# A change to a kernel

A Trainium2 kernel in Tile. Each change is traced through the code before it is run; then its result is given, and at the end why.

## The inputs

From the reference program:

~~~python
D_MODEL = 1024
BATCH = 1
SEQ = 1024
DEPTH = 1
GLA_HEADS = 4
GLA_HEAD_K = 64
GLA_HEAD_V = 128
GLA_DK = GLA_HEADS * GLA_HEAD_K
GLA_DV = GLA_HEADS * GLA_HEAD_V
GLA_GATE_RANK = 16
GLA_GATE_TAU = 16.0
GLA_CHUNK = 64
GLA_NORM_EPS = 1e-5
RWKV_HEADS = 8
RWKV_HEAD = 64
RWKV_DIM = RWKV_HEADS * RWKV_HEAD
RWKV_DECAY_RANK = 64
RWKV_ICLR_RANK = 64
RWKV_GATE_RANK = 128
RWKV_GN_EPS = 64e-5
ATT_HEADS = 8
ATT_HEAD = 64
ATT_DIM = ATT_HEADS * ATT_HEAD
DILATED_PATTERNS = ((128, 1), (512, 4), (2048, 16))
ATT_BLOCK = 128
N_BRANCH = 3
FFN_HIDDEN = -(-8 * D_MODEL // (3 * 256)) * 256
LN_EPS = 1e-5
DEEPNORM_ALPHA = (2 * DEPTH) ** 0.25
DEEPNORM_BETA = (8 * DEPTH) ** -0.25
GLA_WIDTHS = (GLA_DK, GLA_DK, GLA_DV, GLA_GATE_RANK, GLA_DV)
RWKV_WIDTHS = (RWKV_DIM, RWKV_DIM, RWKV_DIM, RWKV_DECAY_RANK, RWKV_ICLR_RANK, RWKV_GATE_RANK)
ATT_WIDTHS = (ATT_DIM, ATT_DIM, ATT_DIM)
RWKV_IN = sum(RWKV_WIDTHS)
D_IN = sum(GROUP_WIDTHS)
_first_inputs = setup_inputs
~~~

The reference program's inputs, by name, type and shape:

~~~text
x: float32 [1, 1024, 1024]
c: float32 [1, 1024]
w_ada: float32 [1, 1024, 6144]
b_ada: float32 [1, 6144]
w_in: float32 [1, 1024, 7952]
gla_w_alpha: float32 [1, 16, 256]
gla_b_alpha: float32 [1, 256]
gla_norm_g: float32 [1, 128]
rwkv_mu: float32 [1, 1792]
rwkv_w0: float32 [1, 512]
rwkv_w_up: float32 [1, 64, 512]
rwkv_a0: float32 [1, 512]
rwkv_a_up: float32 [1, 64, 512]
rwkv_g_up: float32 [1, 128, 512]
rwkv_k_k: float32 [1, 512]
rwkv_k_a: float32 [1, 512]
rwkv_r_k: float32 [1, 8, 64]
rwkv_gn_g: float32 [1, 512]
rwkv_gn_b: float32 [1, 512]
w_branch: float32 [1, 3, 512, 1024]
w_out: float32 [1, 1024, 1024]
ln1_g: float32 [1, 1024]
ln1_b: float32 [1, 1024]
ffn_w1: float32 [1, 1024, 5632]
ffn_w2: float32 [1, 2816, 1024]
ln2_g: float32 [1, 1024]
ln2_b: float32 [1, 1024]
~~~

## The kernel

This version passes the check below. Parts that the changes do not touch are left out, as marked.

~~~python
import math
from contextlib import ExitStack, contextmanager
import concourse.bass as bass
import concourse.tile as tile
from concourse import mybir
from concourse._compat import with_exitstack
from concourse.masks import make_identity
F32 = mybir.dt.float32
F32R = mybir.dt.float32r
I32 = mybir.dt.int32
AF = mybir.ActivationFunctionType
OP = mybir.AluOpType
PSUM = bass.MemoryType.PSUM
DRAM = bass.MemoryType.DRAM
P = 128
D = 1024
T = 1024
KT = D // P
NTT = T // P
HF = 512
CH = 64
NCH = T // CH
HID = 2816
NHB = HID // P
ALPHA = 2.0 ** 0.25
KAPPA = math.exp(-0.5)
LN2 = math.log(2.0)
HI = 100000
PF = (24, 24, 24, 29)
PIECES = ((0, 2), (2, 2), (4, 2), (6, 2))
MIX = (16, 3, 16, 8)
GATES_R, GATES_G, GATES_A = (4, 4, 5, 6), (0, 1), (0, 0, 0, 1)
G_Q, G_K, G_V, G_A, G_G = 0, 256, 512, 1024, 1040
R_0 = 1552
A_Q, A_K, A_V = 3344, 3856, 4368
GATE = 4880
@with_exitstack
def trunk(ctx: ExitStack, tc: tile.TileContext, a: dict, out: bass.AP, scratch: dict):
    nc = tc.nc
    PE, V, S, G = nc.tensor, nc.vector, nc.scalar, nc.gpsimd
    mm = PE.matmul
# ... lines 42 to 49 left out
    const = ctx.enter_context(tc.tile_pool(name="const", bufs=1))
    wpool = ctx.enter_context(tc.tile_pool(name="wpool", bufs=2))
    ident = const.tile([P, P], F32, name="ident")
    make_identity(nc, ident)
    bones = const.tile([P, P], F32, name="bones")
# ... lines 55 to 57 left out
    cen = const.tile([P, P], F32, name="cen")
    V.scalar_tensor_tensor(cen, bones, -1.0 / 64, ident, op0=OP.mult, op1=OP.add)
    ones = const.tile([P, P], F32, name="ones")
    V.memset(ones, 1.0)
    cst = const.tile([P, 8], F32, name="cst")
# ... lines 63 to 65 left out
    am_mask = const.tile([P, P], F32, name="am_mask")
    for q in range(2):
        r = slice(64 * q, 64 * q + 64)
        G.affine_select(out=am_mask[r, CH:P], in_=ones[r, 0:CH], pattern=[[1, CH]], compare_op=OP.is_ge,
                        fill=0.0, base=0, channel_multiplier=-1)
        G.affine_select(out=am_mask[r, 0:CH], in_=ones[r, 0:CH], pattern=[[1, CH]], compare_op=OP.is_gt,
                        fill=0.0, base=0, channel_multiplier=-1)
    col_of = {}
    cv = const.tile([P, P], F32, name="cv")
    def col(name, i=0):
        return cv[:, col_of[name] + i:col_of[name] + i + 1]
    dv = const.tile([P, 64], F32, name="dv")
    DV = {"omu": 0, "hw0": 14, "ha0": 18, "hka": 22, "omka": 26, "hng": 30}
    def dcol(name, i=0):
        return dv[:, DV[name] + i:DV[name] + i + 1]
    sh1 = const.tile([P, 8], F32, name="sh1")
    sc1 = const.tile([P, 8], F32, name="sc1")
    u2s = const.tile([P, 8], F32, name="u2s")
    u2b = const.tile([P, 8], F32, name="u2b")
    bada = const.tile([P, 48], F32, name="bada")
    def split(raw, hi, lo_):
        S.activation(hi, raw, AF.Copy)
        V.tensor_tensor(lo_, raw, hi.bitcast(F32), OP.subtract)
    def wblock(src, nk, pool=wpool):
        raw = pool.tile([P, nk, P], F32, name="wraw", tag="wraw")
        nc.sync.dma_start(raw, src.rearrange("(k p) c -> p k c", p=P))
        wh = pool.tile([P, nk, P], F32R, name="wh", tag="wh")
        wl = pool.tile([P, nk, P], F32R, name="wl", tag="wl")
# ... lines 94 to 102 left out
    def follow(marks, key):
        with ExitStack() as order:
            if key in marks:
                order.enter_context(tc.issue_after(marks[key]))
            yield
    first = {}
    last, dense_ins = [], []
    def dense(ps, wh, wl, uh, ul, nk, halves=(0, 1)):
        with ExitStack() as order:
            if len(last) > 3:
                order.enter_context(tc.issue_after(last[-1]))
            for k in range(nk):
                for w, u in ((wh, uh), (wh, ul), (wl, uh)):
                    for h in halves:
                        i = mm(ps[:, h * HF:(h + 1) * HF], w[:, k, :], u[k][h],
                               start=(k == 0 and w is wh and u is uh), stop=(k == nk - 1 and w is wl))
                        dense_ins.append(i.ins)
        last.append(i.ins)
    uctx = ExitStack()
    upool = uctx.enter_context(tc.tile_pool(name="upool", bufs=1))
    uh = [[upool.tile([P, HF], F32R, name=f"uh{k}{h}") for h in range(2)] for k in range(KT)]
    ul = [[upool.tile([P, HF], F32R, name=f"ul{k}{h}") for h in range(2)] for k in range(KT)]
    def ada(pool, col0, n, bufs):
        acc = None
        for k in range(KT):
            wt = pool.tile([P, n], F32, name="wada", bufs=bufs)
            nc.sync.dma_start(wt, w_ada[k * P:(k + 1) * P, col0:col0 + n])
            new = pool.tile([P, n], F32, name="acc" if k < KT - 1 else "sum", bufs=2 if k < KT - 1 else 2)
            if acc is None:
                V.tensor_scalar(new, wt, csil[:, k:k + 1], None, op0=OP.mult)
            else:
                V.scalar_tensor_tensor(new, wt, csil[:, k:k + 1], acc, op0=OP.mult, op1=OP.add)
            acc = new
        return acc
    def bcast(src, off, n):
        return bass.AP(tensor=src.tensor, offset=src.offset + off, ap=[[0, P], [1, n]])
    def half(h):
        return slice(h * HF, (h + 1) * HF)
    mix_ctx = ExitStack()
    gpool = uctx.enter_context(tc.tile_pool(name="gpool", bufs=2))
    psd = mix_ctx.enter_context(tc.tile_pool(name="psd", bufs=2, space=PSUM))
    def proj(c0, pool=None, psum=None, up=HI):
        with tc.high_priority(offset=up):
            wh, wl = wblock(w_in[:, c0:c0 + P], KT, pool or wpool)
        with tc.high_priority(offset=-HI - 64 * len(last)):
            ps = (psum or psd).tile([P, T], F32, name="psd", tag="psd")
            dense(ps, wh, wl, uh, ul, KT)
        return ps
    def shifted(blk, dst, **kw):
        ps = proj(R_0 + blk * P, **kw)
        with tc.high_priority(offset=HI):
            S.activation(dst, ps, AF.Identity, scale=dcol("omu", blk))
            V.scalar_tensor_tensor(dst[:, 1:T], ps[:, 0:T - 1], col("rwkv_mu", blk), dst[:, 1:T],
                                   op0=OP.mult, op1=OP.add)
    csil = const.tile([P, 8], F32, name="csil")
    with tc.tile_pool(name="p0", bufs=1) as p0, tc.tile_pool(name="ps0", bufs=2, space=PSUM) as ps0, \
            tc.tile_pool(name="ps1", bufs=1, space=PSUM) as ps1:
        rows = p0.tile([P, P], F32, name="rows")
        crow = p0.tile([56, P], F32, name="crow")
        at = 0
# ... lines 163 to 175 left out
        def load(k0, n):
            wq = p0.tile([P, KT, 2, 256], F32, name="wq", bufs=3)[:, :, :, 0:n * P]
            for k in range(0, KT, 4):
                for i in range(2):
                    nc.sync.dma_start(wq[:, k:k + 4, i, :], w_ada[
                        k * P:(k + 4) * P, i * D + k0 * P:i * D + (k0 + n) * P].rearrange("(k p) c -> p k c", p=P))
            xq = p0.tile([P, NTT, 256], F32, name="xq", bufs=3)[:, :, 0:n * P]
            nc.sync.dma_start(xq, x[:, k0 * P:(k0 + n) * P].rearrange("(t p) c -> p t c", p=P))
            return wq, xq
        with tc.high_priority(offset=3 * HI):
            ahead = [load(*PIECES[0])]
            pt = ps0.tile([P, 56], F32, name="pt", tag="t")
            PE.transpose(pt, crow, ident[0:56, 0:56])
            cth = const.tile([P, 8], F32, name="cth")
# ... lines 190 to 197 left out
        def modulation(j):
            wq, acc = ahead[j][0], None
            n = PIECES[j][1]
            for k in range(KT):
                new = p0.tile([P, 2, 256], F32, name="acc", bufs=3)[:, :, 0:n * P]
# ... lines 203 to 210 left out
        def finish(j, acc):
            k0, n = PIECES[j]
            pc = ps0.tile([P, 2, 2], F32, name="pc", tag="t")
            for i in range(2):
                for k in range(n):
                    mm(pc[:, i, k:k + 1], acc[:, i, k * P:(k + 1) * P], ones[:, 0:1], start=True, stop=True)
            V.tensor_tensor(sh1[:, k0:k0 + n], pc[:, 0, 0:n], bada[:, k0:k0 + n], OP.add)
            i = V.scalar_tensor_tensor(sc1[:, k0:k0 + n], pc[:, 1, 0:n], 1.0, bada[:, k0 + 8:k0 + 8 + n],
                                       op0=OP.add, op1=OP.add)
            first.setdefault("m", i.ins)
        def modulate(j):
            k0, n = PIECES[j]
            for k in range(k0, k0 + n):
                for h in range(2):
                    px = ps0.tile([P, 4, P], F32, name="px", tag="t")
                    for t in range(4):
                        PE.transpose(px[:, t, :], ahead[j][1][:, 4 * h + t, (k - k0) * P:(k - k0 + 1) * P], ident)
                    u = p0.tile([P, HF], F32, name="u", bufs=3)
# ... lines 229 to 249 left out
        pt = ps0.tile([P, P], F32, name="pt", tag="t")
# ... lines 251 to 260 left out
        with tc.high_priority(offset=HI):
            k0 = gpool.tile([P, T], F32, name="k0", tag="gate")
            shifted(4, k0, pool=p0, psum=ps1, up=2 * HI)
    psm = mix_ctx.enter_context(tc.tile_pool(name="psm", bufs=1, space=PSUM, reuse_waits="tile"))
    psc = mix_ctx.enter_context(tc.tile_pool(name="psc", bufs=2, space=PSUM, reuse_waits="tile"))
    psy = mix_ctx.enter_context(tc.tile_pool(name="psy", bufs=1, space=PSUM, reuse_waits="tile"))
    mixc_ctx = ExitStack()
    mixc = mixc_ctx.enter_context(tc.tile_pool(name="mixc", bufs=1, reuse_waits="tile"))
    reset = mixc.tile([P, NCH, CH], F32, name="reset")
# ... lines 270 to 273 left out
    def gate(count):
        for _ in range(min(count, len(gates))):
            g = gates.pop(0)
            ps = proj(GATE + g * P)
            th = gpool.tile([P, T], F32, name="gate", tag="gate")
            S.activation(th, ps, AF.Tanh, scale=0.5)
            nc.scalar.dma_start(scratch["gate"][g * P:(g + 1) * P, :], th)
    def rwkv():
        with ExitStack() as rc:
            t4 = rc.enter_context(tc.tile_pool(name="rw4", bufs=6, reuse_waits="tile"))
            bkp = rc.enter_context(tc.tile_pool(name="rwb", bufs=1, reuse_waits="tile"))
            early = rc.enter_context(tc.tile_pool(name="rw0", bufs=1, reuse_waits="tile"))
            two = rc.enter_context(tc.tile_pool(name="rw2", bufs=1, reuse_waits="tile"))
            one = rc.enter_context(tc.tile_pool(name="rw1", bufs=1, reuse_waits="tile"))
            tmp = rc.enter_context(tc.tile_pool(name="rwt", bufs=1, reuse_waits="tile"))
            ups = early.tile([P, RWKV], F32, name="ups")
            nc.scalar.dma_start(ups[0:64], a["rwkv_w_up"].rearrange("o k n -> (o k) n"))
            nc.scalar.dma_start(ups[64:128], a["rwkv_a_up"].rearrange("o k n -> (o k) n"))
            gup = one.tile([P, RWKV], F32, name="gup")
            nc.scalar.dma_start(gup, a["rwkv_g_up"].rearrange("o k n -> (o k) n"))
            lo = early.tile([P, T], F32, name="lo")
            shifted(12, lo, up=2 * HI)
            S.activation(lo[0:64], lo[0:64], AF.Tanh)
            glo = one.tile([P, T], F32, name="glo")
# ... lines 298 to 302 left out
    RWKV = 512
    def prep(hp, two, bkp, t4, ups, lo):
        cs = slice(hp * P, (hp + 1) * P)
        def t4t(name):
            return t4.tile([P, T], F32, name=name, tag="t")
        def v3(t):
            return t.rearrange("p (c t) -> p c t", t=CH)
        sg = t4t("sg")
        for h in range(2):
            pw = psm.tile([P, HF], F32, name="pw", tag="m")
            mm(pw, ups[0:64, cs], lo[0:64, half(h)], start=True, stop=True)
            S.activation(sg[:, half(h)], pw, AF.Tanh, bias=dcol("hw0", hp), scale=0.5)
        G.tensor_scalar(sg, sg, 0.5, 0.5, op0=OP.mult, op1=OP.add)
        cum = t4t("cum")
        V.tensor_tensor_scan(cum, reset, sg, 0.0, op0=OP.mult, op1=OP.add)
        E = t4.tile([P, NCH, CH + 1], F32, name="E", tag="t")
        G.memset(E[:, :, 0:1], 1.0)
        S.activation(E[:, :, 1:CH + 1], v3(cum), AF.Exp, scale=-KAPPA)
        dcys = two.tile([P, NCH], F32, name="dcys", bufs=2)
        V.tensor_copy(dcys[:, :, None], E[:, :, CH:CH + 1])
        Ei = t4t("Ei")
        S.activation(Ei, cum, AF.Exp, scale=KAPPA)
# ... lines 325 to 330 left out
        S.activation(kk, k, AF.Square, scale=col("rwkv_k_k", hp))
        ri = t4t("ri")
        for h in range(2):
            pk = psm.tile([P, HF], F32, name="pk", tag="m")
            mm(pk, bones, kk[:, half(h)], start=True, stop=True)
            V.tensor_scalar(ri[:, half(h)], pk, 1e-24, None, op0=OP.max)
        S.activation(ri, ri, AF.Ln, scale=2.0 ** 17)
        S.activation(ri, ri, AF.Exp, scale=-0.5, bias=c_kk)
        V.scalar_tensor_tensor(kk, k, col("rwkv_k_k", hp), ri, op0=OP.mult, op1=OP.mult)
        AR = two.tile([P, NCH, 2, CH], F32, name="AR", bufs=2)
        V.scalar_tensor_tensor(AR[:, :, 0, :], v3(kk), -1.0, E[:, :, 0:CH], op0=OP.mult, op1=OP.mult)
        th = t4t("th")
        for h in range(2):
            pa = psm.tile([P, HF], F32, name="pa", tag="m")
# ... lines 345 to 349 left out
        BK = bkp.tile([P, NCH, 2, CH], F32, name="BK")
        V.scalar_tensor_tensor(th, th, 1.0, kk, op0=OP.add, op1=OP.mult)
# ... lines 352 to 360 left out
        bv = two.tile([P, T], F32, name="bv")
        for h in range(2):
            pb = psm.tile([P, HF], F32, name="pb", tag="m")
            mm(pb, bones, rk[:, half(h)], start=True, stop=True)
            V.tensor_tensor(bv[:, half(h)], pb, v[:, half(h)], OP.mult)
        gate(GATES_R[hp])
        back = 48 * (GATES_R[hp] - 3) - PF[hp]
        return AR, BK, bv, v, dcys, len(dense_ins) - back
    def core(hp, two, tmp, t4, gup, glo, AR, BK, bv, v, dcys, behind):
        cs = slice(hp * P, (hp + 1) * P)
        def among(n):
            return tc.issue_after(dense_ins[min(behind + n, len(dense_ins) - 1)])
        BKT = two.tile([P, NCH, P], F32, name="BKT")
        for g in range(4):
            pt = psc.tile([P, 4, P], F32, name="pt", tag="m")
            for j in range(4):
                PE.transpose(pt[:, j, :], BK[:, 4 * g + j].rearrange("p a b -> p (a b)"), ident)
            S.activation(BKT[:, 4 * g:4 * g + 4, :], pt, AF.Copy)
        UV = two.tile([P, NCH, P], F32, name="UV")
        for g in range(2):
            pt = psc.tile([P, 4, P], F32, name="pt", tag="m")
            for j in range(4):
                mm(pt[:, j, :], v[:, (4 * g + j) * P:(4 * g + j + 1) * P], cen, start=True, stop=True)
            S.activation(UV[64:128, 8 * g:8 * g + 8:2, :], pt[0:64], AF.Copy)
            V.tensor_copy(UV[64:128, 8 * g + 1:8 * g + 8:2, :], pt[64:128])
        AM = two.tile([P, 32, P], F32, name="AM")
        am4 = am_mask[:, None, :].to_broadcast([P, 4, P])
        for g in range(8):
            pm = psc.tile([P, 4, P], F32, name="pm", tag="m")
            for j in range(4):
                hd, c = divmod(4 * g + j, 16)
                hr = slice(64 * hd, 64 * hd + 64)
                mm(pm[:, j, :], BK[hr, c].rearrange("p a b -> p (a b)"), AR[hr, c].rearrange("p a b -> p (a b)"),
                   start=True, stop=True)
            V.tensor_tensor(AM[:, 4 * g:4 * g + 4, :], pm, am4, OP.mult)
        X = t4.tile([64, 32, 32], F32, name="X", tag="t")
        for q in range(2):
            b = slice(32 * q, 32 * q + 32)
            V.transpose(X[b], AM[b, :, b].rearrange("p n t -> p t n"))
        TI = t4.tile([64, 32, 32], F32, name="TI", tag="t")
        G.memset(TI, 0.0)
        G.memset(TI.rearrange("p i j -> p (i j)")[:, 0:1024:33], 1.0)
        tw = t4.tile([64, 32 * 32], F32, name="tw", tag="t")
        for s in range(31):
            ni, nj = 31 - s, s + 1
            t3 = tw[:, 0:ni * nj].rearrange("p (i j) -> p i j", j=nj)
            V.tensor_tensor(t3, X[:, s + 1:32, s:s + 1].to_broadcast([64, ni, nj]),
                            TI[:, s:s + 1, 0:nj].to_broadcast([64, ni, nj]), OP.mult)
            V.tensor_tensor(TI[:, s + 1:32, 0:nj], TI[:, s + 1:32, 0:nj], t3, OP.add)
        TN = t4.tile([32, 32, 32], F32, name="TN", tag="t")
        V.transpose(TN.rearrange("p n j -> p j n"), TI[0:32].rearrange("p i j -> p j i"))
        FS = t4.tile([64, 32, 32], F32, name="FS", tag="t")
        for g in range(2):
            pf = psc.tile([64, 16, 32], F32, name="pf", tag="m")
            for j in range(16):
                n = 16 * g + j
                with among(n // MIX[0]):
                    mm(pf[32:64, j, :], AM[0:32, n, 32:64], TN[:, n, :], start=True, stop=True,
                       tile_position=(0, 32))
            S.activation(FS[32:64, 16 * g:16 * g + 16, :], pf[32:64], AF.Copy)
        TT = AM[0:64, :, 0:64]
        for q in range(2):
            b = slice(32 * q, 32 * q + 32)
            V.transpose(TT[b, :, b].rearrange("p n t -> p t n"), TI[b])
        for g in range(4):
            pa = psc.tile([P, 4, CH], F32, name="pav", tag="m")
            for j in range(4):
                c = 4 * g + j
                for hd in range(2):
                    hr = slice(64 * hd, 64 * hd + 64)
                    with among(32 // MIX[0] + c // MIX[3]):
                        mm(pa[hr, j, :], AM[64:128, 16 * hd + c, 0:64], UV[64:128, c, hr], start=True, stop=True)
            S.activation(UV[0:64, 4 * g:4 * g + 4, 0:64], pa[0:64], AF.Copy)
            V.tensor_copy(UV[0:64, 4 * g:4 * g + 4, 64:128], pa[64:128])
        for g in range(2):
            pf = psc.tile([64, 16, 32], F32, name="pf", tag="m")
            for j in range(16):
                n = 16 * g + j
                with among(32 // MIX[0] + NCH // MIX[3] + MIX[1] + n // MIX[2]):
                    mm(pf[0:32, j, :], FS[32:64, n, :], TT[32:64, n, 32:64], start=True, stop=True,
                       tile_position=(32, 0))
            S.activation(TT[0:32, 16 * g:16 * g + 16, 32:64], pf[0:32], AF.Copy)
        states = [two.tile([P, P], F32, name=f"st{i}") for i in range(2)]
        for st in states:
            G.memset(st, 0.0)
        Sst = None
        for c in range(NCH):
            W = UV[0:64, c, :]
            if Sst is not None:
                W = tmp.tile([64, P], F32, name="W", bufs=2)
                pw = psc.tile([P, CH], F32, name="pw2", tag="m")
                for hd in range(2):
                    hr = slice(64 * hd, 64 * hd + 64)
                    mm(pw[hr], AR[hr, c, 0, :], Sst[hr, hr], start=True, stop=True)
                for hd in range(2):
                    hr = slice(64 * hd, 64 * hd + 64)
                    V.tensor_tensor(W[:, hr], pw[hr], UV[0:64, c, hr], OP.add)
            pu = psc.tile([P, CH], F32, name="pu", tag="m")
            for hd in range(2):
                hr = slice(64 * hd, 64 * hd + 64)
                mm(pu[hr], TT[:, 16 * hd + c, :], W[:, hr], start=True, stop=True)
            for hd in range(2):
                hr = slice(64 * hd, 64 * hd + 64)
                S.activation(UV[0:64, c, hr], pu[hr], AF.Copy)
            if c < NCH - 1:
                pst = psc.tile([P, CH], F32, name="pst", tag="m")
                for hd in range(2):
                    hr = slice(64 * hd, 64 * hd + 64)
                    mm(pst[hr], BKT[:, c, hr], UV[:, c, hr], start=True, stop=True)
                Snew = states[c % 2]
                if Sst is not None:
                    sd = tmp.tile([P, CH], F32, name="sd", bufs=2)
                for hd in range(2):
                    hr = slice(64 * hd, 64 * hd + 64)
                    dcy = dcys[hr, c:c + 1]
                    if Sst is None:
                        V.tensor_scalar(Snew[hr, hr], pst[hr], dcy, None, op0=OP.mult)
                    else:
                        G.tensor_scalar(sd[hr], Sst[hr, hr], dcy, 1.0, op0=OP.mult, op1=OP.mult)
                        V.scalar_tensor_tensor(Snew[hr, hr], pst[hr], dcy, sd[hr], op0=OP.mult, op1=OP.add)
            if c % 8 == 0:
                py = psy.tile([P, 8, CH], F32, name="py", tag="y")
            if Sst is not None:
                mm(py[:, c % 8, :], Sst, AR[:, c, 1, :], start=True, stop=False)
            for hd in range(2):
                hr = slice(64 * hd, 64 * hd + 64)
                mm(py[hr, c % 8, :], UV[:, c, hr], AM[:, 16 * hd + c, 64:128], start=Sst is None,
                   stop=True)
            if c < NCH - 1:
                Sst = Snew
            if c % 8 == 7:
                h = c // 8
                hs = half(h)
                yc = py.rearrange("p a b -> p (a b)")
                sq = tmp.tile([P, HF], F32, name="sq")
                S.activation(sq, yc, AF.Square, scale=0.125)
                pvr = psc.tile([P, HF], F32, name="pvr", tag="m")
                mm(pvr, bones, sq, start=True, stop=True)
                S.activation(sq, pvr, AF.Ln, bias=c_gneps)
                S.activation(sq, sq, AF.Exp, scale=-0.5)
                yn = tmp.tile([P, HF], F32, name="yn")
                V.tensor_tensor(yn, yc, sq, OP.mult)
                S.activation(yn, yn, AF.Identity, scale=col("rwkv_gn_g", hp), bias=col("rwkv_gn_b", hp))
                G.tensor_tensor(yn, yn, bv[:, hs], OP.add)
                pg = psc.tile([P, HF], F32, name="pg", tag="m")
                mm(pg, gup[:, cs], glo[:, hs], start=True, stop=True)
                V.tensor_tensor(yn, pg, yn, OP.mult)
                nc.scalar.dma_start(scratch["o_b"][cs, hs], yn)
    def gla(lr):
        with ExitStack() as rc:
            one = rc.enter_context(tc.tile_pool(name="gl1", bufs=1, reuse_waits="tile"))
            tmp = rc.enter_context(tc.tile_pool(name="glt", bufs=1, reuse_waits="tile"))
            late = rc.enter_context(tc.tile_pool(name="gll", bufs=1, reuse_waits="tile"))
            raw = one.tile([P, KT, 16], F32, name="garaw")
            nc.scalar.dma_start(raw, w_in[:, G_A:G_A + 16].rearrange("(k p) c -> p k c", p=P))
            ghl = one.tile([P, KT, P], F32R, name="ghl")
            V.memset(ghl.bitcast(F32), 0.0)
            S.activation(ghl[:, :, 0:16], raw, AF.Copy)
            V.tensor_tensor(ghl[:, :, 16:32], raw, ghl[:, :, 0:16].bitcast(F32), OP.subtract)
            gh = one.tile([P, KT, P], F32R, name="gh")
            V.memset(gh.bitcast(F32), 0.0)
            S.activation(gh[:, :, 0:16], raw, AF.Copy)
            pga = psd.tile([P, T], F32, name="pga", tag="psd")
            for k in range(KT):
                for w, u in ((ghl, uh), (gh, ul)):
                    for h in range(2):
                        mm(pga[:, half(h)], w[:, k, :], u[k][h], start=(k == 0 and w is ghl),
                           stop=(k == KT - 1 and w is gh))
            ga = one.tile([32, T], F32, name="ga")
            S.activation(ga, pga[0:32], AF.Copy)
            wa = one.tile([32, 256], F32, name="wa")
            for i in range(2):
                nc.scalar.dma_start(wa[16 * i:16 * i + 16], a["gla_w_alpha"].rearrange("o k n -> (o k) n"))
            def keys(gp):
                q = tmp.tile([P, T], F32, name="gq")
                ps = proj(G_Q + gp * P)
                S.activation(q, ps, AF.Copy)
                k = tmp.tile([P, T], F32, name="gk")
                ps = proj(G_K + gp * P)
                S.activation(k, ps, AF.Copy)
                zt = tmp.tile([P, T], F32, name="zt")
                az = tmp.tile([P, T], F32, name="az")
                for h in range(2):
                    pz = psm.tile([P, HF], F32, name="pz", tag="m")
# ... lines 545 to 552 left out
                E = tmp.tile([P, NCH, CH], F32, name="gE")
                S.activation(E, az3, AF.Exp, scale=1.0 / 16)
                S.activation(zt, az, AF.Exp, scale=-1.0 / 16)
                dec = tmp.tile([P, NCH], F32, name="dec", bufs=2)
                V.tensor_copy(dec[:, :, None], E[:, :, CH - 1:CH])
                q3 = q.rearrange("p (c t) -> p c t", t=CH)
                AQ = late.tile([P, 2, NCH, CH], F32, name="AQ", bufs=2)
# ... lines 560 to 568 left out
                for g in range(2):
                    pa = psm.tile([P, 8, CH], F32, name="pa", tag="m")
# ... lines 571 to 580 left out
                KD = late.tile([P, NCH, CH], F32, name="KD")
                for g in range(2):
                    pt = psm.tile([P, 4, P], F32, name="pt", tag="m")
# ... lines 584 to 596 left out
            def values(gp, jobs):
                VS = late.tile([P, 2, NCH, P], F32, name="VS")
                sgg = [None, None]
                for hd in range(2):
                    hr = slice(64 * hd, 64 * hd + 64)
                    ot = slice(64 - 64 * hd, 128 - 64 * hd)
                    vraw = tmp.tile([P, T], F32, name="gv")
# ... lines 604 to 606 left out
                    for g in range(2):
                        pt = psc.tile([P, 4, P], F32, name="pt", tag="m")
# ... lines 609 to 613 left out
                    gth = tmp.tile([P, T], F32, name="gth")
                    S.activation(gth, ps, AF.Tanh, scale=0.5)
                    sgg[hd] = late.tile([P, T], F32, name="sgg", bufs=2)
# ... lines 617 to 619 left out
            def states(dec, KD, VS):
                for c in range(NCH - 1):
                    pd = psc.tile([P, P], F32, name="pd", tag="m")
                    for hd in range(2):
                        hr = slice(64 * hd, 64 * hd + 64)
                        ot = slice(64 - 64 * hd, 128 - 64 * hd)
                        mm(pd[hr], KD[ot, c, :], VS[ot, hd, c, :], start=True, stop=True)
                    for hd in range(2):
                        hr = slice(64 * hd, 64 * hd + 64)
                        V.scalar_tensor_tensor(VS[hr, hd, c + 1, :], VS[hr, hd, c, :], dec[hr, c:c + 1], pd[hr],
                                               op0=OP.mult, op1=OP.add)
            def outputs(gp, AQ, VS, sgg):
                for hd in range(2):
                    for g in range(2):
                        po = psy.tile([P, 8, CH], F32, name="po", tag="y")
# ... lines 635 to 638 left out
                        sq = late.tile([P, HF], F32, name="gsq")
                        S.activation(sq, pof, AF.Square, scale=128.0 ** -0.5)
                        pv = psc.tile([P, HF], F32, name="pv", tag="m")
# ... lines 642 to 645 left out
                        oa = late.tile([P, HF], F32, name="oa", bufs=1)
# ... lines 647 to 663 left out
    def attention():
        with ExitStack() as rc:
            one = rc.enter_context(tc.tile_pool(name="at1", bufs=1, reuse_waits="tile"))
            tmp = rc.enter_context(tc.tile_pool(name="att", bufs=1, reuse_waits="tile"))
            heads = [(slice(64 * i, 64 * i + 64), slice(64 - 64 * i, 128 - 64 * i)) for i in range(2)]
            def operands(hp):
                Q2 = one.tile([P, 2, T], F32R, name="Q2", bufs=2)
# ... lines 671 to 675 left out
                K2 = one.tile([P, 2, T], F32R, name="K2", bufs=2)
                KL = one.tile([P, T], F32R, name="KL", bufs=2)
# ... lines 678 to 682 left out
                v = gpool.tile([P, T], F32, name="av", tag="gate")
                ps = proj(A_V + hp * P)
                S.activation(v, ps, AF.Copy)
                VT = one.tile([P, 8, P], F32, name="VT", bufs=2)
                for g in range(2):
                    pt = psm.tile([P, 4, P], F32, name="pt", tag="m")
# ... lines 689 to 693 left out
            di = tmp.tile([P, 8, P], I32, name="di", tag="sc", bufs=3)
            G.iota(di, pattern=[[-P, 8], [-1, P]], base=7 * P, channel_multiplier=1)
            dist = one.tile([P, T], F32, name="dist")
            V.tensor_copy(dist, di.rearrange("p a b -> p (a b)"))
            m = tmp.tile([P, 8, P], F32, name="m", tag="sc", bufs=3)
# ... lines 699 to 704 left out
            lct = one.tile([P, 8, P], F32, name="lc")
# ... lines 706 to 719 left out
            def biases(hp):
                tabs = []
                for hd in range(2):
                    tb = tmp.tile([P, T], F32, name=f"tb{hd}")
                    V.scalar_tensor_tensor(tb, dist, -(2.0 ** -(2 * hp + hd + 1)), lc, op0=OP.mult, op1=OP.add)
                    tabs.append(tb)
                return tabs
            def weights(hp, qi, hd):
# ... lines 728 to 732 left out
                sc = tmp.tile([P, T], F32, name="sc", bufs=3)
                mx = tmp.tile([P, 5], F32, name="mx", bufs=4)
                parts = [(0, min(n, HF))] + ([(HF, n)] if n > HF else [])
                for pi, (k0, k1) in enumerate(parts):
                    pss = psc.tile([P, HF], F32, name="pss", tag="m")
# ... lines 738 to 747 left out
            def flip(qi, hd, sc, PT):
                for i, k0 in enumerate(range(0, qi + 1, 4)):
                    nk = min(4, qi + 1 - k0)
                    pt = psm.tile([P, 4, P], F32, name="pt", tag="m")
                    for j in range(nk):
                        PE.transpose(pt[:, j, :], sc[:, (k0 + j) * P:(k0 + j + 1) * P], ident)
                    dst = PT[:, k0:k0 + nk, (qi % 2) * P:(qi % 2 + 1) * P]
                    if (i + hd) % 2:
                        V.tensor_copy(dst, pt[:, 0:nk, :])
                    else:
                        S.activation(dst, pt[:, 0:nk, :], AF.Copy)
            def mix(hp, g, PTs):
                VT = ops[hp][3]
                po = psy.tile([P, 2 * P], F32, name="po", tag="y")
                nk = 2 * g + 2
                for kj in range(nk):
                    q0 = P if kj == nk - 1 else 0
                    for hd, (hr, _) in enumerate(heads):
                        mm(po[hr, q0:2 * P], VT[:, kj, hr], PTs[hd][:, kj, q0:2 * P], start=(kj == 0),
                           stop=(kj == nk - 1))
                oc = tmp.tile([P, 2 * P], F32, name="oc", bufs=2)
                V.tensor_copy(oc, po)
                nc.scalar.dma_start(scratch["o_c"][hp * P:(hp + 1) * P, 2 * P * g:2 * P * (g + 1)], oc)
# ... lines 771 to 773 left out
            for i in range(len(items) + 2):
# ... lines 775 to 783 left out
                if i >= 2:
                    hp, g, qi, hd = items[i - 2]
                    if (g, hd) not in PTs:
                        PTs[g, hd] = tmp.tile([P, 6 + 2 * (g % 2), 2 * P], F32, name=f"PT{hd}{g % 2}")
# ... lines 788 to 790 left out
    def late_rows(lr, h):
        cs = slice(4 * h, 4 * h + 4)
        def row(i, dst, acc):
            br = lr.tile([P, HF], F32, name="br", bufs=1)
            nc.gpsimd.dma_start(br, bcast(a["b_ada"], i * D + h * HF, HF))
            pr = psy.tile([P, HF], F32, name="pr", tag="y")
            with tc.issue_after(dense_ins[-1]):
                mm(pr, ones, acc, start=True, stop=True)
            V.scalar_tensor_tensor(br, pr, 1.0, br, op0=OP.add, op1=OP.add)
            nc.gpsimd.dma_start(scratch["rows"][dst:dst + 1, half(h)], br[0:1])
        def columns(i, dst, acc):
            pc = psy.tile([P, 4], F32, name="pc", tag="y")
# ... lines 803 to 806 left out
            if i == 3:
                t = lr.tile([P, 4], F32, name="u2t")
# ... lines 809 to 823 left out
    with tc.high_priority(offset=HI):
        rwkv()
        with tc.tile_pool(name="lr", bufs=2, side="right", reuse_waits="tile") as lr:
# ... lines 827 to 830 left out
    par = [uctx.enter_context(tc.tile_pool(name="par0", bufs=1, reuse_waits="tile"))]
    par_ctx = ExitStack()
    par.append(par_ctx.enter_context(tc.tile_pool(name="par1", bufs=1, reuse_waits="tile")))
    parts = [[[[pool.tile([P, HF], F32R, name=f"o{m}{k}{h}") for h in range(2)] for m in "hl"] for k in range(4)]
             for pool in par]
    with tc.tile_pool(name="mrg", bufs=1, reuse_waits="tile") as mrg:
        order_n = (1, 0, 2)
        def operand(i, k):
            for h in range(2):
                o = par[1].tile([P, HF], F32, name="ord", bufs=4)
                nc.scalar.dma_start(o, scratch[("o_a", "o_b", "o_c")[order_n[i]]][k * P:(k + 1) * P, half(h)])
                split(o, *(m[h] for m in parts[i % 2][k]))
# ... lines 843 to 845 left out
        for i, n in enumerate(order_n):
            for d in range(KT):
                wh, wl = wblock(w_br[n * 512:(n + 1) * 512, d * P:(d + 1) * P], 4)
                th = gpool.tile([P, T], F32, name="gate", tag="gate")
                nc.scalar.dma_start(th, scratch["gate"][n * D + d * P:n * D + (d + 1) * P, :])
                pj = psd.tile([P, T], F32, name="pj", tag="psd")
                dense(pj, wh, wl, [o[0] for o in parts[i % 2]], [o[1] for o in parts[i % 2]], 4)
                if i == 0:
                    acc[d] = mrg.tile([P, T], F32, name=f"macc{d}")
# ... lines 855 to 865 left out
        def out_weights(k, parts, pool=wpool):
            raw = pool.tile([P, D], F32, name="woraw", tag="wraw")
            nc.sync.dma_start(raw, w_out[k * P:(k + 1) * P, :])
            for h in range(2):
                split(raw[:, half(h)], *(m[h] for m in parts))
            return parts
# ... lines 872 to 878 left out
    def load_row(pool, src, off, name):
        t = pool.tile([P, D], F32, name=name, bufs=1)
        nc.scalar.dma_start(t, bcast(src, off, D))
        return t
    def norm_scale(pool, st):
        mv = pool.tile([P, 4], F32, name="mv", bufs=2)
        V.bn_aggr(mv[:, 0:2], st)
        S.activation(mv[:, 2:3], mv[:, 1:2], AF.Sqrt, bias=c_eps)
        V.reciprocal(mv[:, 2:3], mv[:, 2:3])
        V.scalar_tensor_tensor(mv[:, 3:4], mv[:, 0:1], -1.0, mv[:, 2:3], op0=OP.mult, op1=OP.mult)
        return mv
    pso = ctx.enter_context(tc.tile_pool(name="pso", bufs=1, space=PSUM, reuse_waits="tile"))
    with tc.tile_pool(name="wo", bufs=2, reuse_waits="tile") as wo:
        for k in range(4, KT):
            ws.append(out_weights(k, [[wo.tile([P, HF], F32R, name=f"wo{m}{k}{h}", bufs=1) for h in range(2)]
                                      for m in "hl"]))
        g1row = load_row(wo, scratch["rows"][0:1, :], 0, "g1row")
        for t in range(NTT):
            h2, o2 = divmod(t, 4)
            tl = slice(o2 * P, (o2 + 1) * P)
            pts = [pso.tile([P, 4, P], F32, name="ptn", tag="t", bufs=2) for _ in range(2)]
            acc = pso.tile([P, D], F32, name="woa", tag=f"o{t % 3}")
# ... lines 901 to 906 left out
            t1 = gpool.tile([P, D], F32, name="t1", tag="gate")
            st = wo.tile([P, 2, 6], F32, name="st", bufs=2)
            for h in range(2):
                xt = par[1].tile([P, HF], F32, name="xt", tag="ord", bufs=4)
# ... lines 911 to 917 left out
            for g, pt in enumerate(pts):
# ... lines 919 to 921 left out
                ut = par[1].tile([P, 4, P], F32, name="ut", tag="ord", bufs=4)
# ... lines 923 to 928 left out
    f2a = ctx.enter_context(tc.tile_pool(name="f2a", bufs=4, side="right", reuse_waits="tile"))
    with tc.tile_pool(name="f1", bufs=2, reuse_waits="tile") as f1:
        blocks = {}
        def block(j):
            i, part = divmod(j, 2)
            c0 = part * HID + i * P
            return pso.tile([P, T], F32, name="pgu", tag=f"o{(j + 2) % 3}"), *wblock(w1[:, c0:c0 + P], KT)
# ... lines 936 to 938 left out
        for j in range(2 * NHB):
# ... lines 940 to 944 left out
            if j % 2:
                i = j // 2
                sg = f1.tile([P, T], F32, name="sg")
                S.activation(sg, blocks.pop(j - 1)[0], AF.Silu)
                ht = f1.tile([P, T], F32, name="ht")
# ... lines 950 to 952 left out
    with tc.tile_pool(name="f2", bufs=2, reuse_waits="tile") as f2, \
            tc.tile_pool(name="f2l", bufs=4, reuse_waits="tile") as f2l:
        LATE = (4, 6)
# ... lines 956 to 958 left out
        V.tensor_scalar(ag, ag, ALPHA, None, op0=OP.mult)
        V.tensor_scalar(ab, ab, ALPHA, None, op0=OP.mult)
        for grp in range(2):
            hs = half(grp)
            acc = []
            for t in range(4):
                if t < 3:
                    both = pso.tile([P, T], F32, name="accf", tag=f"o{(t + 1) % 3}")
                    acc.append([both[:, half(h)] for h in range(2)])
                else:
                    acc.append([pso.tile([P, HF], F32, name="accf", tag="t", bufs=2) for _ in range(2)])
            def operands(k, pool):
                raw = f2a.tile([P, D], F32, name="w2raw", bufs=2)
                nc.sync.dma_start(raw, w2[k * P:(k + 1) * P, :])
                wh = pool.tile([P, D], F32R, name="w2h")
                wl = pool.tile([P, D], F32R, name="w2l")
                split(raw, wh, wl)
                raw = f2a.tile([P, HF], F32, name="hraw", bufs=2)
                nc.scalar.dma_start(raw, scratch["h"][k * P:(k + 1) * P, hs])
                hh = pool.tile([P, HF], F32R, name="hh")
                hl = pool.tile([P, HF], F32R, name="hl")
                split(raw, hh, hl)
                return wh, wl, hh, hl
            def step(k, t, ops, halves=(0, 1)):
                wh, wl, hh, hl = ops
                for m_, w_ in ((hh, wh), (hh, wl), (hl, wh)):
                    for h in halves:
                        mm(acc[t][h], m_[:, t * P:(t + 1) * P], w_[:, half(h)],
                           start=(k == 0 and m_ is hh and w_ is wh), stop=(k == NHB - 1 and m_ is hl))
            x1s = []
            for t in range(4):
                x1 = f2.tile([P, D], F32, name="x1r", bufs=4)
# ... lines 991 to 1000 left out
            for t in range(4):
# ... lines 1002 to 1006 left out
                t1 = f2.tile([P, D], F32, name="t1f", bufs=4)
                st = f2.tile([P, 2, 6], F32, name="st", bufs=2)
# ... lines 1009 to 1013 left out
                for h in range(2):
                    S.activation(t1[:, half(h)], t1[:, half(h)], AF.Identity, scale=mv[:, 2:3], bias=mv[:, 3:4])
                    E = V if t == 3 and grp == 1 else G
# ... lines 1017 to 1019 left out
_INS = ["x", "c", "w_ada", "b_ada", "w_in", "gla_w_alpha", "gla_b_alpha", "gla_norm_g", "rwkv_mu", "rwkv_w0",
        "rwkv_w_up", "rwkv_a0", "rwkv_a_up", "rwkv_g_up", "rwkv_k_k", "rwkv_k_a", "rwkv_r_k", "rwkv_gn_g",
        "rwkv_gn_b", "w_branch", "w_out", "ln1_g", "ln1_b", "ffn_w1", "ffn_w2", "ln2_g", "ln2_b"]
_SCRATCH = {"o_a": (512, T), "o_b": (512, T), "o_c": (512, T), "n1": (T, D), "h": (HID, T), "rows": (2, D),
            "gate": (3 * D, T)}
def kernel(**inputs):
# ... lines 1026 to 1030 left out
    for name in _INS:
        arr = _np.ascontiguousarray(inputs[name])
        arrays[f"in_{name}_dram"] = arr
        args[name] = nc.dram_tensor(f"in_{name}_dram", arr.shape, mybir.dt.from_np(arr.dtype),
                                    kind="ExternalInput").ap()
    out = nc.dram_tensor("out_0_dram", (1, T, D), F32, kind="ExternalOutput").ap()
    with tile.TileContext(nc) as tc, tc.tile_pool(name="scratch", bufs=1, space=DRAM) as dram:
        scratch = {n: dram.tile(list(s), F32, name="s_" + n) for n, s in _SCRATCH.items()}
# ... lines 1039 to 1042 left out
~~~

## The check

Each version is built for the chip and then run in the instruction-level simulator with its race detector on. The run must end, and the outputs must be finite and agree with the reference within bounds. A version can fail by a data race, a semaphore race, a deadlock, NaN or inf, wrong values, a read of memory that it has not written, or a refusal by the build. The simulator fills memory that was never written with NaN and refuses most reads of bytes that still belong to an earlier tile. Tile gives a tile its slot at its first write; tiles of one tag take their slots in the order in which the code first writes them, while other ready work may be reordered; a deadlock over slots is found when the kernel is built. The race detector takes semaphore waits and drains, with what follows from them, as order. Queue order serves between TensorE's matmuls and transposes, except in the row-tile case below; on another engine it does not order a compute instruction's write after an earlier compute instruction's read, whatever the distance. It also counts as data races, when nothing orders them, two engines on one PSUM bank and 32-partition quadrant, reads included; two matmuls from different row tiles of one tiling mode into one bank and quadrant; and two Pool instructions in which different Q7 cores both read or both write the same 16 partitions, the cores being counted from each operand's start partition. A wait on an engine's compute instruction covers its earlier compute instructions. Most reads of SBUF or PSUM bytes last written under another tensor's name are refused, padding included.

## Change 1, to the kernel above

~~~diff
--- before.py
+++ after.py
@@ -383,20 +383,21 @@
                 mm(pt[:, j, :], v[:, (4 * g + j) * P:(4 * g + j + 1) * P], cen, start=True, stop=True)
             S.activation(UV[64:128, 8 * g:8 * g + 8:2, :], pt[0:64], AF.Copy)
             V.tensor_copy(UV[64:128, 8 * g + 1:8 * g + 8:2, :], pt[64:128])
-        AM = two.tile([P, 32, P], F32, name="AM")
-        am4 = am_mask[:, None, :].to_broadcast([P, 4, P])
-        for g in range(8):
-            pm = psc.tile([P, 4, P], F32, name="pm", tag="m")
+        AM = two.tile([P, 2, 32, CH], F32, name="AM")
+        am4 = am_mask.rearrange("p (a t) -> p a t", a=2)[:, :, None, :].to_broadcast([P, 2, 4, CH])
+        for g in range(4):
+            pm = [psc.tile([P, 2, 4, CH], F32, name="pm", tag="m") for _ in range(2)]
             for j in range(4):
-                hd, c = divmod(4 * g + j, 16)
-                hr = slice(64 * hd, 64 * hd + 64)
-                mm(pm[:, j, :], BK[hr, c].rearrange("p a b -> p (a b)"), AR[hr, c].rearrange("p a b -> p (a b)"),
-                   start=True, stop=True)
-            V.tensor_tensor(AM[:, 4 * g:4 * g + 4, :], pm, am4, OP.mult)
+                c = 4 * g + j
+                for hd in range(2):
+                    hr = slice(64 * hd, 64 * hd + 64)
+                    mm(pm[hd][:, :, j], BK[hr, c].rearrange("p a b -> p (a b)"), AR[hr, c], start=True, stop=True)
+            for hd in range(2):
+                V.tensor_tensor(AM[:, :, 8 * g + hd:8 * g + 8:2], pm[hd], am4, OP.mult)
         X = t4.tile([64, 32, 32], F32, name="X", tag="t")
         for q in range(2):
             b = slice(32 * q, 32 * q + 32)
-            V.transpose(X[b], AM[b, :, b].rearrange("p n t -> p t n"))
+            V.transpose(X[b], AM[b, 0, :, b].rearrange("p n t -> p t n"))
         TI = t4.tile([64, 32, 32], F32, name="TI", tag="t")
         G.memset(TI, 0.0)
         G.memset(TI.rearrange("p i j -> p (i j)")[:, 0:1024:33], 1.0)
@@ -415,10 +416,10 @@
             for j in range(16):
                 n = 16 * g + j
                 with among(n // MIX[0]):
-                    mm(pf[32:64, j, :], AM[0:32, n, 32:64], TN[:, n, :], start=True, stop=True,
+                    mm(pf[32:64, j, :], AM[0:32, 0, n, 32:64], TN[:, n, :], start=True, stop=True,
                        tile_position=(0, 32))
             S.activation(FS[32:64, 16 * g:16 * g + 16, :], pf[32:64], AF.Copy)
-        TT = AM[0:64, :, 0:64]
+        TT = AM[0:64, 0]
         for q in range(2):
             b = slice(32 * q, 32 * q + 32)
             V.transpose(TT[b, :, b].rearrange("p n t -> p t n"), TI[b])
@@ -429,7 +430,7 @@
                 for hd in range(2):
                     hr = slice(64 * hd, 64 * hd + 64)
                     with among(32 // MIX[0] + c // MIX[3]):
-                        mm(pa[hr, j, :], AM[64:128, 16 * hd + c, 0:64], UV[64:128, c, hr], start=True, stop=True)
+                        mm(pa[hr, j, :], AM[64:128, 0, 2 * c + hd], UV[64:128, c, hr], start=True, stop=True)
             S.activation(UV[0:64, 4 * g:4 * g + 4, 0:64], pa[0:64], AF.Copy)
             V.tensor_copy(UV[0:64, 4 * g:4 * g + 4, 64:128], pa[64:128])
         for g in range(2):
@@ -443,63 +444,61 @@
         states = [two.tile([P, P], F32, name=f"st{i}") for i in range(2)]
         for st in states:
             G.memset(st, 0.0)
+        Ws = [two.tile([P, P], F32, name=f"W{i}") for i in range(2)]
+        for W in Ws:
+            G.memset(W[64:128], 0.0)
         Sst = None
         for c in range(NCH):
-            W = UV[0:64, c, :]
-            if Sst is not None:
-                W = tmp.tile([64, P], F32, name="W", bufs=2)
-                pw = psc.tile([P, CH], F32, name="pw2", tag="m")
-                for hd in range(2):
-                    hr = slice(64 * hd, 64 * hd + 64)
-                    mm(pw[hr], AR[hr, c, 0, :], Sst[hr, hr], start=True, stop=True)
-                for hd in range(2):
-                    hr = slice(64 * hd, 64 * hd + 64)
-                    V.tensor_tensor(W[:, hr], pw[hr], UV[0:64, c, hr], OP.add)
-            pu = psc.tile([P, CH], F32, name="pu", tag="m")
+            W = Ws[c % 2]
+            if Sst is None:
+                V.tensor_copy(W[0:64], UV[0:64, c])
+            else:
+                pw = psc.tile([P, P], F32, name="pw2", tag="m")
+                mm(pw, AR[:, c].rearrange("p a b -> p (a b)"), Sst, start=True, stop=True)
+                V.tensor_tensor(W[0:64], pw[0:64], UV[0:64, c], OP.add)
+            pu = psc.tile([P, P], F32, name="pu", tag="m")
+            mm(pu, AM[:, 0, 2 * c:2 * c + 2].rearrange("p h t -> p (h t)"), W, start=True, stop=True)
             for hd in range(2):
                 hr = slice(64 * hd, 64 * hd + 64)
-                mm(pu[hr], TT[:, 16 * hd + c, :], W[:, hr], start=True, stop=True)
-            for hd in range(2):
-                hr = slice(64 * hd, 64 * hd + 64)
-                S.activation(UV[0:64, c, hr], pu[hr], AF.Copy)
+                S.activation(UV[0:64, c, hr], pu[hr, hr], AF.Copy)
             if c < NCH - 1:
-                pst = psc.tile([P, CH], F32, name="pst", tag="m")
-                for hd in range(2):
-                    hr = slice(64 * hd, 64 * hd + 64)
-                    mm(pst[hr], BKT[:, c, hr], UV[:, c, hr], start=True, stop=True)
+                pst = psc.tile([P, P], F32, name="pst", tag="m")
+                mm(pst, BKT[:, c], UV[:, c], start=True, stop=True)
                 Snew = states[c % 2]
                 if Sst is not None:
-                    sd = tmp.tile([P, CH], F32, name="sd", bufs=2)
+                    sd = tmp.tile([P, P], F32, name="sd", bufs=2)
+                    G.tensor_scalar(sd, Sst, dcys[:, c:c + 1], 1.0, op0=OP.mult, op1=OP.mult)
                 for hd in range(2):
                     hr = slice(64 * hd, 64 * hd + 64)
                     dcy = dcys[hr, c:c + 1]
                     if Sst is None:
-                        V.tensor_scalar(Snew[hr, hr], pst[hr], dcy, None, op0=OP.mult)
+                        V.tensor_scalar(Snew[hr, hr], pst[hr, hr], dcy, None, op0=OP.mult)
                     else:
-                        G.tensor_scalar(sd[hr], Sst[hr, hr], dcy, 1.0, op0=OP.mult, op1=OP.mult)
-                        V.scalar_tensor_tensor(Snew[hr, hr], pst[hr], dcy, sd[hr], op0=OP.mult, op1=OP.add)
-            if c % 8 == 0:
-                py = psy.tile([P, 8, CH], F32, name="py", tag="y")
+                        V.scalar_tensor_tensor(Snew[hr, hr], pst[hr, hr], dcy, sd[hr, hr], op0=OP.mult, op1=OP.add)
+            if c % 4 == 0:
+                py = psy.tile([P, 4, 2, CH], F32, name="py", tag="y")
             if Sst is not None:
-                mm(py[:, c % 8, :], Sst, AR[:, c, 1, :], start=True, stop=False)
-            for hd in range(2):
-                hr = slice(64 * hd, 64 * hd + 64)
-                mm(py[hr, c % 8, :], UV[:, c, hr], AM[:, 16 * hd + c, 64:128], start=Sst is None,
-                   stop=True)
+                mm(py[:, c % 4], Sst, AR[:, c, 1:2, :].to_broadcast([P, 2, CH]), start=True, stop=False)
+            mm(py[:, c % 4], UV[:, c], AM[:, 1, 2 * c:2 * c + 2], start=Sst is None, stop=True)
             if c < NCH - 1:
                 Sst = Snew
+            if c % 8 == 3:
+                yc = tmp.tile([P, 8, CH], F32, name="yc")
+            if c % 4 == 3:
+                for hd in range(2):
+                    hr = slice(64 * hd, 64 * hd + 64)
+                    S.activation(yc[hr, c % 8 - 3:c % 8 + 1], py[hr, :, hd], AF.Copy)
             if c % 8 == 7:
                 h = c // 8
                 hs = half(h)
-                yc = py.rearrange("p a b -> p (a b)")
+                yn = yc.rearrange("p a b -> p (a b)")
                 sq = tmp.tile([P, HF], F32, name="sq")
-                S.activation(sq, yc, AF.Square, scale=0.125)
+                S.activation(sq, yn, AF.Square, scale=0.125)
                 pvr = psc.tile([P, HF], F32, name="pvr", tag="m")
                 mm(pvr, bones, sq, start=True, stop=True)
                 S.activation(sq, pvr, AF.Ln, bias=c_gneps)
                 S.activation(sq, sq, AF.Exp, scale=-0.5)
-                yn = tmp.tile([P, HF], F32, name="yn")
-                V.tensor_tensor(yn, yc, sq, OP.mult)
+                V.tensor_tensor(yn, yn, sq, OP.mult)
                 S.activation(yn, yn, AF.Identity, scale=col("rwkv_gn_g", hp), bias=col("rwkv_gn_b", hp))
                 G.tensor_tensor(yn, yn, bv[:, hs], OP.add)
                 pg = psc.tile([P, HF], F32, name="pg", tag="m")
~~~

### Trace

1. Hunks in order.
- H1: `AM` becomes [P,2,32,CH] with block index 2c+hd. `am4` is reshaped. `pm` becomes two psc tiles (tag "m", bufs 2) with strided matmul outputs.
- H2: the `X` transpose reads `AM[b, 0, :, b]`.
- H3: the `pf` stationary operand and `TT = AM[0:64, 0]`.
- H4: the `pa` stationary index becomes `2 * c + hd`.
- H5: new `Ws` in pool `two`; `pw`, `pu`, `pst` become [P,P] with one matmul each; `sd` becomes [P,P]; `py` becomes [P,4,2,CH]; new SBUF `yc`; `yn` aliases `yc`.

2. H1, banks. Each `pm[hd]` is 2·4·64·4 = 2048 B, one bank. Both are live and psc has 2 slots. Their readers follow the 8 matmuls and need no further tag "m" tile, so no slot cycle arises. Head 0 runs on rows 0:64 and head 1 on rows 64:128, which are different row tiles. The Trainium skill, "PSUM — Partial Sum Buffer", says different row tiles must not write one bank at once. `pm[hd]` gives each its own live tile, and so its own bank. Every matmul has `start=True, stop=True`; a later start clears bits, not data, and nothing accumulates. The output `pm[hd][:, :, j]` is [P,2,64] with step 256 elements, matching the moving `AR[hr, c]` of [64,2,64].

3. H1, indices. g=0, hd=0 writes blocks 0,2,4,6 for c=0..3; hd=1 writes 1,3,5,7. g=2, hd=0 writes 16..22 for c=8..11. g=3, hd=1: slice 25:32:2 gives 25,27,29,31 for c=12..15. All equal 2c+hd, and all 32 blocks are written in both halves. `am4` has a=0 on mask columns 0:64 (strict) and a=1 on 64:128 (inclusive), as before. The operands have three free dims, one of them in PSUM, and all start at partition 0.

4. H2 to H4. `X`, `TI`, `TN`, `FS` treat n only as a label, and each reads and writes the same n, so the new ordering carries through. `AM[0:32, 0, n, 32:64]` is the old `AM[0:32, n, 32:64]`. The `TT` writes stay on partitions 0:64 of a=0. `AM[64:128, 0, 2 * c + hd]` is [64,64], the old columns 0:64 for that head and chunk. `TT[32:64, n, 0:32]` holds masked zeros: on partition s≥32 the strict mask keeps only t>s.

5. `W`. `G.memset(W[64:128], 0.0)` writes the lower half, and the copy (c=0) or the add (c≥1) writes `W[0:64]` before `pu` reads it. Every byte is written under `W0` or `W1`. Reuse at c+2 is a write after the TensorE read, which Tile tracks on the tile.

6. Pool neighbours of the new memsets. The order is `st0`, `st1` (128 partitions), then `W0[64:128]`, `W1[64:128]`. Could two Pool instructions with different cores write the same 16 partitions? Counted from the start partition, the W memset puts core 0 on partitions 64:80, while `G.memset(st, 0.0)` puts core 4 there. Both are writes, to different tiles. The check's wording is "different Q7 cores both read or both write the same 16 partitions", and it stands in the list of data races beside cases that need no common bytes. The unchanged code has a similar pattern: `G.affine_select(out=am_mask[r, ...])` with q=0,1 covers disjoint partitions, so these two do not test this against each other. The removed `G.tensor_scalar(sd[hr], Sst[hr, hr], ...)` with hd=1 started at 64, and had 128-partition Pool neighbours such as `G.tensor_tensor(yn, yn, bv...)` and the `G.tensor_scalar(sg...)` of the next pair. It also read `Sst[64:128, 64:128]`, bytes last written by VectorE. That version passes, which suggests the rule acts on overlapping bytes or that Tile adds the wait. For `W`, the only Pool access to those bytes is the single memset of that tile generation, and slot reuse for the next hp waits on the release. The suspicion is reduced but not fully closed.

7. `pw`. The stationary `AR[:, c]` is [128,128] with columns (a,t). Rows 0:64 of the output are a=0: the sum over k of A[k,t]·Sst[k,v]. `Sst` is block diagonal, because `G.memset(st, 0.0)` zeroes it and only `Snew[hr, hr]` is written afterwards. Column block hd therefore picks head hd, and `pw[0:64]` equals the old pair of results placed side by side.

8. `pu`. `AM[:, 0, 2 * c:2 * c + 2]` merges (h t) contiguously into 128 columns; c=15 gives 30:32. Partitions 64:128 of `AM` hold finite masked values from step 3 and meet zeros in `W`. `pu[hr, hr]` is TT_hd transposed times `W[:, hr]`, as before. Both copies are on ScalarE, so no second engine is on the bank.

9. `pst` and state. `BKT[:, c]` by `UV[:, c]` gives [128,128], and the diagonal blocks equal the old products. `UV[0:64, c]` was rewritten by the `pu` copies just above. `sd` reads all of `Sst`, including the memset zeros, which Pool wrote from start 0 and now reads from start 0, so the cores are the same. `Sst`, `dcys` and `sd` all start at 0. The VectorE update reads `pst`, `dcy` and `sd` from the same start partition. For c=1, `Sst`=st0 and `Snew`=st1; for c=2, `Snew`=st0 while `Sst`=st1. At c=15 no update is made and `Sst`=st0, from c=14.

10. `py`. It is 4·2·64·4 = 2048 B, one bank, and psy has bufs 1. At c=0 there is a single matmul with start. At c≥1 the start matmul clears the bank bits and writes columns (c%4)·128..+128 on all four quadrants. The next matmul, without start, adds on exactly those columns. Both use 128 rows, so queue order serves. The moving operand `AR[:, c, 1:2, :].to_broadcast([P, 2, CH])` has a step of 0 on a later dim. The Trainium skill does not say whether TensorE takes such a step; as a read it is an ordinary step and count pair. For partition block hd the wanted result is column h=hd: `UV[:, c, hr]` against `AM[:, 1, 2c+hd]`, plus the state term, which is the same for both h.

11. `yc`. c=3 allocates it and writes 0:4; c=7 writes 4:8 (7−3=4). c=11 allocates again (11%8=3) and writes 0:4; c=15 writes 4:8. `py[hr, :, hd]` is [64,4,64] and takes the diagonal. `py` is read at c=3 before the new tile's first write at c=4. With bufs 1, the second `yc` waits for the store `nc.scalar.dma_start(scratch["o_b"][cs, hs], yn)` of the first, which depends only on work up to c=7, so no cycle forms. The in-place multiply follows the ScalarE Square read through the `sq` chain.

12. Space. In `two`, `AM` stays 16 KiB and `Ws` adds 1024 B. In `tmp`, `W` removes 1024 B, `sd` adds 512 B, and `yc` replaces `yn` at 2048 B. The net is +512 B per partition. The total cannot be formed, since parts of `rwkv` and `prep` are left out. PSUM bank counts are unchanged.

13. Weighing. No printed line gives a certain fault: values, first writes, slots and banks close in steps 2 to 11. The possible faults are a build refusal (512 B of growth, the zero-step moving operand) and the Pool core rule on the W memsets. The riskiest new access is `mm(pu, ..., W, ...)` over all 128 rows, closed by `G.memset(W[64:128], 0.0)`. The version is expected to pass.

Verdict before the run: it passes the check (chance of passing: 71 in 100).

### Result

The version passed the check. It also gave the right result on a Trainium2 chip.

## Why change 1 passed

A near version failed with a data race:

~~~text
PsumBankConflict: PSUM bank conflict (core 0): PE WRITE(pm_1111) and the earlier PE WRITE(pm_1111) both use PSUM bank 5, partitions 0-31, and nothing orders them: the earlier instruction is PE instruction #373 and engine PE is only synchronized with PE instructions through #367. PSUM collision: two Tensor Engine matmuls from different row tiles (stationary operands at SBUF partitions 0 and 64, tiling mode 64x128) write the same PSUM bank quadrant (partitions 0-127 and 0-127) without ordering. The PE array runs different row tiles of one tiling mode concurrently; on trn2 this is NRT error 1004 (PSUM_COLLISION) at 4 or more fp32 columns per matmul and silently wrong sums at 1-2 columns.
[cut]
~~~

From that version to this one:

~~~diff
--- before.py
+++ after.py
@@ -386,11 +386,13 @@
         AM = two.tile([P, 2, 32, CH], F32, name="AM")
         am4 = am_mask.rearrange("p (a t) -> p a t", a=2)[:, :, None, :].to_broadcast([P, 2, 4, CH])
-        for g in range(8):
-            pm = psc.tile([P, 2, 4, CH], F32, name="pm", tag="m")
+        for g in range(4):
+            pm = [psc.tile([P, 2, 4, CH], F32, name="pm", tag="m") for _ in range(2)]
             for j in range(4):
-                c, hd = divmod(4 * g + j, 2)
-                hr = slice(64 * hd, 64 * hd + 64)
-                mm(pm[:, :, j], BK[hr, c].rearrange("p a b -> p (a b)"), AR[hr, c], start=True, stop=True)
-            V.tensor_tensor(AM[:, :, 4 * g:4 * g + 4], pm, am4, OP.mult)
+                c = 4 * g + j
+                for hd in range(2):
+                    hr = slice(64 * hd, 64 * hd + 64)
+                    mm(pm[hd][:, :, j], BK[hr, c].rearrange("p a b -> p (a b)"), AR[hr, c], start=True, stop=True)
+            for hd in range(2):
+                V.tensor_tensor(AM[:, :, 8 * g + hd:8 * g + 8:2], pm[hd], am4, OP.mult)
         X = t4.tile([64, 32, 32], F32, name="X", tag="t")
         for q in range(2):
~~~

The riskiest place is the `pm` loop. `BK[hr, c]` is the stationary operand, at partition 0 for hd=0 and 64 for hd=1: two row tiles. Each matmul writes 128 columns on all 128 partitions. The rule comes from the Trainium skill, "PSUM — Partial Sum Buffer": different row tiles must not write one bank at once, and software must order them. The message agrees, including error 1004 from 4 fp32 columns.

The near version has one `pm` per g and `c, hd = divmod(4 * g + j, 2)`, so j=0..3 gives hd=0,1,0,1 into the same 2048 B tile. That matches the message: both writes name `pm_1111`, bank 5, stationary partitions 0 and 64. The pair is likely two neighbouring j. Disjoint columns do not help.

This version keeps the heads apart with `pm = [psc.tile([P, 2, 4, CH], ...) for _ in range(2)]` and `mm(pm[hd][:, :, j], ...)`. The two tiles are live together in the 2 slots of `psc`, so each bank gets one row tile. A slot is reused only after its VectorE read. The original kernel was protected by `divmod(4 * g + j, 16)`, which keeps hd constant within each g.

The merged `pu` matmul is right because `G.memset(W[64:128], 0.0)` cancels partitions 64:128 of `AM`.

The trace in hindsight. Step 2 decided it: `pm[hd]` gives each row tile its own bank, the line the near version lacks. Step 13 ranked the `pu` read of `W` as riskiest; the near version's run points to `pm`.

Step 6 rested on a guess about the Pool core rule; the race detector reported nothing for the `W` memsets. Step 12 could not form the space total because lines are left out; the build accepted the 512 B of growth. Step 10's doubt about the zero-step moving operand is settled for this shape by the build and the right result on the chip.

To carry over. When a change reorders matmuls whose stationary operands start at different partitions, such as 0 and 64, list for each PSUM tile which row tiles write it. Where unordered writes from different row tiles of one tiling mode would meet in one 32-partition quadrant of a bank, each row tile needs its own live PSUM tile, or a wait or an explicit drain between the writes; disjoint columns of one bank are not enough. Outputs in different quadrants may share a tile, as the original `mm(pw[hr], AR[hr, c, 0, :], ...)` did.
